# Range of weight units whose low-part split GpSimd shares with VectorE, and the length of the GpSimd unit loop

A Trainium2 kernel in raw Bass, reviewed for correctness before it was run.

## The reference

~~~python
import jax, jax.numpy as jnp
from jax import lax
import numpy as np
import math
D_MODEL = 1024
BATCH = 1
SEQ = 256
DEPTH = 1
CHUNK = 64
EXPAND = 2
E_A = EXPAND * D_MODEL // 2
E_B = EXPAND * D_MODEL // 2
A_GROUPS = 8
A_BLOCK = 128
B_GROUPS = 8
CONV_WIDTH = 31
PLE_DIM = 256
NORM_EPS = 1e-6
LN_EPS = 1e-5
N_IN = 3 * E_A + 3 * E_B + 2 * D_MODEL
SPLIT_IDX = [E_A, 2 * E_A, 3 * E_A, 3 * E_A + E_B, 3 * E_A + 2 * E_B,
             3 * E_A + 3 * E_B, 3 * E_A + 3 * E_B + D_MODEL]
def _rmsnorm(x, g):
    xf = x.astype(jnp.float32)
    y = xf * lax.rsqrt(jnp.mean(xf * xf, axis=-1, keepdims=True) + NORM_EPS)
    return (y * g.astype(jnp.float32)).astype(x.dtype)
def _normalize(x):
    xf = x.astype(jnp.float32)
    mu = jnp.mean(xf, axis=-1, keepdims=True)
    var = jnp.mean(jnp.square(xf - mu), axis=-1, keepdims=True)
    return (xf - mu) * lax.rsqrt(var + LN_EPS)
def _chunk_causal_mask():
    c = jnp.arange(A_BLOCK) // CHUNK
    return c[:, None] >= c[None, :]
def _spatial_gating_branch(u, v, z, ln_g, ln_b, ws, bs):
    b_, s_, _ = v.shape
    v = (_normalize(v) * ln_g.astype(jnp.float32) + ln_b.astype(jnp.float32)).astype(u.dtype)
    ws = jnp.where(_chunk_causal_mask()[None], ws, jnp.zeros_like(ws))
    vb = v.reshape(b_, s_ // A_BLOCK, A_BLOCK, A_GROUPS, E_A // A_GROUPS)
    mixed = jnp.einsum('gij,bnjgc->bnigc', ws, vb) + bs.T[:, :, None]
    mixed = mixed.reshape(b_, s_, E_A)
    return u * mixed * jax.nn.silu(z)
def _conformer_conv_branch(a, a_gate, z, conv_w, conv_b, gn_g, gn_b):
    h = a * jax.nn.sigmoid(a_gate)
    h = lax.conv_general_dilated(
        h, conv_w[:, None, :].astype(h.dtype), window_strides=(1,),
        padding=[(CONV_WIDTH - 1, 0)], dimension_numbers=('NWC', 'WIO', 'NWC'),
        feature_group_count=E_B) + conv_b
    b_, s_, _ = h.shape
    hn = _normalize(h.reshape(b_, s_, B_GROUPS, E_B // B_GROUPS)).reshape(b_, s_, E_B)
    hn = (hn * gn_g.astype(jnp.float32) + gn_b.astype(jnp.float32)).astype(a.dtype)
    return jax.nn.silu(hn) * jax.nn.silu(z)
def first_inputs(seed: int = 0) -> dict:
    key = jax.random.key(seed)
    ks = jax.random.split(key, 20)
    f32 = jnp.float32
    nrm = lambda k, shape, scale: jax.random.normal(k, shape, f32) * scale
    return {
        "x": nrm(ks[0], (BATCH, SEQ, D_MODEL), 1.0),
        "p": nrm(ks[1], (DEPTH, BATCH, SEQ, PLE_DIM), 1.0),
        "norm_g": 1.0 + nrm(ks[2], (DEPTH, D_MODEL), 0.05),
        "w_in": nrm(ks[3], (DEPTH, D_MODEL, N_IN), D_MODEL ** -0.5),
        "b_in": nrm(ks[4], (DEPTH, N_IN), 0.02),
        "a_ln_g": 1.0 + nrm(ks[5], (DEPTH, E_A), 0.05),
        "a_ln_b": nrm(ks[6], (DEPTH, E_A), 0.02),
        "a_ws": nrm(ks[7], (DEPTH, A_GROUPS, A_BLOCK, A_BLOCK), A_BLOCK ** -0.5),
        "a_bs": 1.0 + nrm(ks[8], (DEPTH, A_GROUPS, A_BLOCK), 0.1),
        "b_conv_w": nrm(ks[9], (DEPTH, CONV_WIDTH, E_B), CONV_WIDTH ** -0.5),
        "b_conv_b": nrm(ks[10], (DEPTH, E_B), 0.02),
        "b_gn_g": 1.0 + nrm(ks[11], (DEPTH, E_B), 0.05),
        "b_gn_b": nrm(ks[12], (DEPTH, E_B), 0.02),
        "w_pa": nrm(ks[13], (DEPTH, E_A, D_MODEL), E_A ** -0.5),
        "w_pb": nrm(ks[14], (DEPTH, E_B, D_MODEL), E_B ** -0.5),
        "w_out": nrm(ks[15], (DEPTH, D_MODEL, D_MODEL), D_MODEL ** -0.5),
        "ple_norm_g": 1.0 + nrm(ks[16], (DEPTH, D_MODEL), 0.05),
        "w_ple_gate": nrm(ks[17], (DEPTH, D_MODEL, D_MODEL), D_MODEL ** -0.5),
        "w_ple": nrm(ks[18], (DEPTH, PLE_DIM, D_MODEL), PLE_DIM ** -0.5),
        "final_g": 1.0 + nrm(ks[19], (D_MODEL,), 0.05),
    }
def first_block(x, p, norm_g, w_in, b_in, a_ln_g, a_ln_b, a_ws, a_bs, b_conv_w, b_conv_b,
              b_gn_g, b_gn_b, w_pa, w_pb, w_out, ple_norm_g, w_ple_gate, w_ple, final_g):
    for i in range(DEPTH):
        h = _rmsnorm(x, norm_g[i])
        proj = jnp.einsum('bsd,dn->bsn', h, w_in[i]) + b_in[i]
        u, v, za, ab, ab_gate, zb, g_a, g_b = jnp.split(proj, SPLIT_IDX, axis=-1)
        y_a = _spatial_gating_branch(jax.nn.gelu(u), jax.nn.gelu(v), za,
                                     a_ln_g[i], a_ln_b[i], a_ws[i], a_bs[i])
        y_b = _conformer_conv_branch(ab, ab_gate, zb, b_conv_w[i], b_conv_b[i],
                                     b_gn_g[i], b_gn_b[i])
        merged = (jax.nn.sigmoid(g_a) * jnp.einsum('bse,ed->bsd', y_a, w_pa[i])
                  + jax.nn.sigmoid(g_b) * jnp.einsum('bse,ed->bsd', y_b, w_pb[i]))
        x = x + jnp.einsum('bsd,de->bse', merged, w_out[i])
        ple_gate = jax.nn.sigmoid(jnp.einsum('bsd,de->bse', _rmsnorm(x, ple_norm_g[i]), w_ple_gate[i]))
        x = x + ple_gate * jnp.einsum('bsk,kd->bsd', p[i], w_ple[i])
    return _rmsnorm(x, final_g)
HEAD_DIM = 64
N_HEADS_A = 8
N_HEADS_B = 8
D_A = N_HEADS_A * HEAD_DIM
D_B = N_HEADS_B * HEAD_DIM
N_IDX_HEADS = 8
IDX_DIM = 64
D_RNN = 512
N_RNN_BLOCKS = 8
RNN_BLOCK = D_RNN // N_RNN_BLOCKS
CONV_WIDTH_2 = 4
LRU_C = 8.0
D_FF = 4 * D_MODEL
MOBA_BLOCK = 256
MOBA_TOPK = 3
DSA_MAX_TOPK = 256
Q_BLOCK = 128
N_BUCKETS = 32
MAX_DISTANCE = 128
N_BRANCHES = 3
N_ATTN_HEADS = N_HEADS_A + N_HEADS_B
EPS = 1e-6
NEG = -1e30
IN_SPLITS = (D_A, D_A, D_A,
             D_B, D_B, D_B,
             N_IDX_HEADS * IDX_DIM,
             IDX_DIM,
             N_IDX_HEADS,
             D_RNN, D_RNN,
             N_BRANCHES * D_MODEL)
D_IN = sum(IN_SPLITS)
IN_OFFSETS = tuple(int(o) for o in np.cumsum(IN_SPLITS)[:-1])
def rms_norm(x, g):
    xf = x.astype(jnp.float32)
    y = xf * lax.rsqrt(jnp.mean(xf * xf, axis=-1, keepdims=True) + EPS)
    return (y * g.astype(jnp.float32)).astype(x.dtype)
def t5_bucket(dist):
    n = jnp.maximum(dist, 0)
    max_exact = N_BUCKETS // 2
    nf = jnp.maximum(n, 1).astype(jnp.float32)
    large = max_exact + (jnp.log(nf / max_exact) / math.log(MAX_DISTANCE / max_exact)
                         * (N_BUCKETS - max_exact)).astype(jnp.int32)
    large = jnp.minimum(large, N_BUCKETS - 1)
    return jnp.where(n < max_exact, n, large)
def moba_attention(q, k, v, bias_tab):
    B, S, H, dh = q.shape
    nb = -(-S // MOBA_BLOCK)
    pad = nb * MOBA_BLOCK - S
    kp = jnp.pad(k, ((0, 0), (0, pad), (0, 0), (0, 0)))
    vp = jnp.pad(v, ((0, 0), (0, pad), (0, 0), (0, 0)))
    kblk = kp.reshape(B, nb, MOBA_BLOCK, H, dh).transpose(0, 3, 1, 2, 4)
    vblk = vp.reshape(B, nb, MOBA_BLOCK, H, dh).transpose(0, 3, 1, 2, 4)
    kmean = jnp.mean(kblk, axis=3)
    n_sel = min(MOBA_TOPK, nb)
    scale = dh ** -0.5
    b_ix = jnp.arange(B)[:, None, None, None]
    h_ix = jnp.arange(H)[None, None, :, None]
    blk_ids = jnp.arange(nb)
    bias_t = bias_tab.T
    def one_block(qb):
        t0 = qb * Q_BLOCK
        cur = t0 // MOBA_BLOCK
        t = t0 + jnp.arange(Q_BLOCK)
        qq = lax.dynamic_slice_in_dim(q, t0, Q_BLOCK, axis=1)
        gate = jnp.einsum('bqhd,bhnd->bqhn', qq, kmean).astype(jnp.float32)
        gate = jnp.where(blk_ids < cur, gate, NEG)
        _, sel = lax.top_k(gate, n_sel)
        sel_ok = sel < cur
        kg = kblk[b_ix, h_ix, sel]
        vg = vblk[b_ix, h_ix, sel]
        s_past = jnp.einsum('bqhd,bqhnkd->bqhnk', qq, kg).astype(jnp.float32) * scale
        pos_past = sel[..., None] * MOBA_BLOCK + jnp.arange(MOBA_BLOCK)
        bias_past = bias_t[h_ix[..., None], t5_bucket(t[None, :, None, None, None] - pos_past)]
        s_past = jnp.where(sel_ok[..., None], s_past + bias_past, NEG)
        k_own = lax.dynamic_slice_in_dim(kp, cur * MOBA_BLOCK, MOBA_BLOCK, axis=1)
        v_own = lax.dynamic_slice_in_dim(vp, cur * MOBA_BLOCK, MOBA_BLOCK, axis=1)
        rel = t[:, None] - (cur * MOBA_BLOCK + jnp.arange(MOBA_BLOCK))[None, :]
        bias_own = bias_tab[t5_bucket(rel)].transpose(0, 2, 1)[None]
        s_own = jnp.einsum('bqhd,bkhd->bqhk', qq, k_own).astype(jnp.float32) * scale + bias_own
        s_own = jnp.where((rel >= 0)[None, :, None, :], s_own, NEG)
        logits = jnp.concatenate([s_past.reshape(B, Q_BLOCK, H, n_sel * MOBA_BLOCK), s_own], axis=-1)
        p = jax.nn.softmax(logits, axis=-1).astype(v.dtype)
        p_past = p[..., :n_sel * MOBA_BLOCK].reshape(B, Q_BLOCK, H, n_sel, MOBA_BLOCK)
        p_own = p[..., n_sel * MOBA_BLOCK:]
        return (jnp.einsum('bqhnk,bqhnkd->bqhd', p_past, vg)
                + jnp.einsum('bqhk,bkhd->bqhd', p_own, v_own))
    out = lax.map(one_block, jnp.arange(S // Q_BLOCK))
    return out.transpose(1, 0, 2, 3, 4).reshape(B, S, H * dh)
def dsa_attention(q, k, v, qi, ki, wi, bias_tab):
    B, S, H, dh = q.shape
    n_keep = min(DSA_MAX_TOPK, S // 4)
    scale = dh ** -0.5
    idx_scale = (N_IDX_HEADS ** -0.5) * (IDX_DIM ** -0.5)
    s_all = jnp.arange(S)
    def one_block(qb):
        t0 = qb * Q_BLOCK
        t = t0 + jnp.arange(Q_BLOCK)
        qq = lax.dynamic_slice_in_dim(q, t0, Q_BLOCK, axis=1)
        qiq = lax.dynamic_slice_in_dim(qi, t0, Q_BLOCK, axis=1)
        wq = lax.dynamic_slice_in_dim(wi, t0, Q_BLOCK, axis=1)
        dots = jnp.einsum('bqhd,bsd->bqhs', qiq, ki)
        score = jnp.einsum('bqh,bqhs->bqs', wq, jax.nn.relu(dots)).astype(jnp.float32) * idx_scale
        score = jnp.where((s_all[None, :] <= t[:, None])[None], score, NEG)
        _, idx = lax.top_k(score, n_keep)
        ok = idx <= t[None, :, None]
        kg = jax.vmap(lambda kk, ii: kk[ii])(k, idx)
        vg = jax.vmap(lambda vv, ii: vv[ii])(v, idx)
        bias = bias_tab[t5_bucket(t[None, :, None] - idx)].transpose(0, 1, 3, 2)
        logits = jnp.einsum('bqhd,bqkhd->bqhk', qq, kg).astype(jnp.float32) * scale + bias
        logits = jnp.where(ok[:, :, None, :], logits, NEG)
        p = jax.nn.softmax(logits, axis=-1).astype(v.dtype)
        return jnp.einsum('bqhk,bqkhd->bqhd', p, vg)
    out = lax.map(one_block, jnp.arange(S // Q_BLOCK))
    return out.transpose(1, 0, 2, 3, 4).reshape(B, S, H * dh)
def causal_depthwise_conv(x, w, b):
    S = x.shape[1]
    xp = jnp.pad(x, ((0, 0), (CONV_WIDTH_2 - 1, 0), (0, 0)))
    y = b
    for i in range(CONV_WIDTH_2):
        y = y + w[i] * xp[:, i:i + S]
    return y
def rg_lru(x, w_r, b_r, w_i, b_i, lam):
    B, S, C = x.shape
    xb = x.reshape(B, S, N_RNN_BLOCKS, RNN_BLOCK)
    r = jax.nn.sigmoid(jnp.einsum('bsnc,ncd->bsnd', xb, w_r).reshape(B, S, C) + b_r)
    i = jax.nn.sigmoid(jnp.einsum('bsnc,ncd->bsnd', xb, w_i).reshape(B, S, C) + b_i)
    log_a = -LRU_C * r.astype(jnp.float32) * jax.nn.softplus(-lam.astype(jnp.float32))
    a = jnp.exp(log_a)
    u = jnp.sqrt(-jnp.expm1(2.0 * log_a)) * (i * x).astype(jnp.float32)
    def combine(left, right):
        a1, b1 = left
        a2, b2 = right
        return a1 * a2, a2 * b1 + b2
    _, h = lax.associative_scan(combine, (a, u), axis=1)
    return h.astype(x.dtype)
def token_mixer(xn, w_in, conv_w, conv_b, w_r, b_r, w_i, b_i, lam, w_pa, w_pb, w_pc, w_o, rel_bias):
    B, S, _ = xn.shape
    proj = xn @ w_in
    (qa, ka, va, qb, kb, vb, qi, ki, wi, xc, yc, gates) = jnp.split(proj, IN_OFFSETS, axis=-1)
    heads_a = lambda z: z.reshape(B, S, N_HEADS_A, HEAD_DIM)
    heads_b = lambda z: z.reshape(B, S, N_HEADS_B, HEAD_DIM)
    y_a = moba_attention(heads_a(qa), heads_a(ka), heads_a(va), rel_bias[:, :N_HEADS_A])
    y_b = dsa_attention(heads_b(qb), heads_b(kb), heads_b(vb),
                        qi.reshape(B, S, N_IDX_HEADS, IDX_DIM), ki, wi, rel_bias[:, N_HEADS_A:])
    y_c = rg_lru(causal_depthwise_conv(xc, conv_w, conv_b), w_r, b_r, w_i, b_i, lam) * jax.nn.gelu(yc)
    g = jax.nn.sigmoid(gates).reshape(B, S, N_BRANCHES, D_MODEL)
    merged = g[:, :, 0] * (y_a @ w_pa) + g[:, :, 1] * (y_b @ w_pb) + g[:, :, 2] * (y_c @ w_pc)
    return merged @ w_o
def squared_relu_mlp(xn, w_up, w_down):
    return jnp.square(jax.nn.relu(xn @ w_up)) @ w_down
def second_inputs(seed: int = 0) -> dict:
    key = jax.random.key(seed)
    ks = jax.random.split(key, 20)
    f32 = jnp.float32
    nrm = lambda k, shape, s: jax.random.normal(k, shape, f32) * s
    u = jax.random.uniform(ks[10], (DEPTH, D_RNN), f32, minval=0.9, maxval=0.999)
    a = u ** (1.0 / LRU_C)
    lam = jnp.log(a) - jnp.log1p(-a)
    return {
        "x": nrm(ks[0], (BATCH, SEQ, D_MODEL), 1.0),
        "rel_bias": nrm(ks[1], (N_BUCKETS, N_ATTN_HEADS), 0.5),
        "norm_mix_g": 1.0 + nrm(ks[2], (DEPTH, D_MODEL), 0.05),
        "w_in": nrm(ks[3], (DEPTH, D_MODEL, D_IN), D_MODEL ** -0.5),
        "conv_w": nrm(ks[4], (DEPTH, CONV_WIDTH_2, D_RNN), CONV_WIDTH_2 ** -0.5),
        "conv_b": nrm(ks[5], (DEPTH, D_RNN), 0.02),
        "w_r": nrm(ks[6], (DEPTH, N_RNN_BLOCKS, RNN_BLOCK, RNN_BLOCK), RNN_BLOCK ** -0.5),
        "b_r": nrm(ks[7], (DEPTH, D_RNN), 0.1),
        "w_i": nrm(ks[8], (DEPTH, N_RNN_BLOCKS, RNN_BLOCK, RNN_BLOCK), RNN_BLOCK ** -0.5),
        "b_i": nrm(ks[9], (DEPTH, D_RNN), 0.1),
        "lru_lambda": lam,
        "w_pa": nrm(ks[11], (DEPTH, D_A, D_MODEL), D_A ** -0.5),
        "w_pb": nrm(ks[12], (DEPTH, D_B, D_MODEL), D_B ** -0.5),
        "w_pc": nrm(ks[13], (DEPTH, D_RNN, D_MODEL), D_RNN ** -0.5),
        "w_o": nrm(ks[14], (DEPTH, D_MODEL, D_MODEL), D_MODEL ** -0.5),
        "norm_mlp_g": 1.0 + nrm(ks[15], (DEPTH, D_MODEL), 0.05),
        "w_up": nrm(ks[16], (DEPTH, D_MODEL, D_FF), D_MODEL ** -0.5),
        "w_down": nrm(ks[17], (DEPTH, D_FF, D_MODEL), D_FF ** -0.5),
        "final_norm_g": 1.0 + nrm(ks[18], (D_MODEL,), 0.05),
    }
def second_block(x, rel_bias, norm_mix_g, w_in, conv_w, conv_b, w_r, b_r, w_i, b_i, lru_lambda,
              w_pa, w_pb, w_pc, w_o, norm_mlp_g, w_up, w_down, final_norm_g):
    for l in range(DEPTH):
        x = x + token_mixer(rms_norm(x, norm_mix_g[l]), w_in[l], conv_w[l], conv_b[l],
                            w_r[l], b_r[l], w_i[l], b_i[l], lru_lambda[l],
                            w_pa[l], w_pb[l], w_pc[l], w_o[l], rel_bias)
        x = x + squared_relu_mlp(rms_norm(x, norm_mlp_g[l]), w_up[l], w_down[l])
    return rms_norm(x, final_norm_g)
def setup_inputs(seed=0):
    out = dict(first_inputs(seed))
    for name, value in second_inputs(seed + 1).items():
        if name != "x":
            out[name + "_2"] = value
    return out
def reference(
    x, p, norm_g, w_in, b_in, a_ln_g, a_ln_b, a_ws, a_bs, b_conv_w, b_conv_b, b_gn_g, b_gn_b,
    w_pa, w_pb, w_out, ple_norm_g, w_ple_gate, w_ple, final_g, rel_bias_2, norm_mix_g_2, w_in_2,
    conv_w_2, conv_b_2, w_r_2, b_r_2, w_i_2, b_i_2, lru_lambda_2, w_pa_2, w_pb_2, w_pc_2, w_o_2,
    norm_mlp_g_2, w_up_2, w_down_2, final_norm_g_2,
):
    x = first_block(
        x, p, norm_g, w_in, b_in, a_ln_g, a_ln_b, a_ws, a_bs, b_conv_w, b_conv_b, b_gn_g,
        b_gn_b, w_pa, w_pb, w_out, ple_norm_g, w_ple_gate, w_ple, final_g,
    )
    return second_block(
        x, rel_bias_2, norm_mix_g_2, w_in_2, conv_w_2, conv_b_2, w_r_2, b_r_2, w_i_2, b_i_2,
        lru_lambda_2, w_pa_2, w_pb_2, w_pc_2, w_o_2, norm_mlp_g_2, w_up_2, w_down_2,
        final_norm_g_2,
    )
_drawn_inputs = setup_inputs
def setup_inputs(seed=0):
    import zlib
    import numpy as np
    out = dict(_drawn_inputs(seed))
    spreads = {}
    factors = {'b_in': 3.315,
     'a_ln_g': 3.936,
     'a_ln_b': 6.404,
     'b_conv_b': 4.24,
     'b_gn_g': 3.392,
     'b_gn_b': 6.577,
     'ple_norm_g': 9.977,
     'b_r_2': 8.0,
     'b_i_2': 7.289,
     'a_bs': 2.895}
    for name, (base, spread) in spreads.items():
        noise = np.random.default_rng([zlib.crc32(name.encode()), seed]).standard_normal(out[name].shape)
        drawn = base * np.exp(spread * noise) if base else spread * noise
        out[name] = __import__('jax').numpy.asarray(drawn.astype(out[name].dtype))
    for name, factor in factors.items():
        out[name] = (out[name] * factor).astype(out[name].dtype)
    return out
~~~

## The kernel before

This version passed the check below.

Parts that the change does not touch are left out, as marked.

~~~python
import numpy as np
import concourse.bass as bass
from concourse import mybir
from contextlib import ExitStack
F32 = mybir.dt.float32
F32R = mybir.dt.float32r
ALU = mybir.AluOpType
ACT = mybir.ActivationFunctionType
P = 128
S = 256
D = 1024
KD = D // P
NR = S // P
TAPS = 31
PAD = TAPS - 1
TAPS2 = 4
DH = 64
HEADS = 8
KEEP = 64
NT = 4
FF = 4096
BW = 384
COPIES = P // (2 * HEADS)
NEG = -1e30
TAKEN = -3e38
EPS = 1e-6
LN_EPS = 1e-5
IDX_SCALE = (HEADS ** -0.5) * (DH ** -0.5)
UW = 2048
SLOTS = 3
LRU_C = 8.0
C_BIN, C_NORM, C_CONVB, C_GNG, C_GNB, C_PLE, C_FIN, C_MIX = 0, 64, 72, 80, 88, 96, 104, 112
D_MLP, D_CW2, D_CB2, D_BR, D_BI, D_LAM, D_LNG, D_LNB = 0, 8, 24, 28, 32, 36, 40, 48
def plan_units():
    units = []
    for j in range(4):
        units += [("ab", j), ("ag", j)]
    for kind, n in (("v", 4), ("u", 4), ("za", 4), ("zb", 4), ("ga", 4), ("gb", 4), ("pa", 4), ("pb", 4),
                    ("ple", 1), ("out", 4), ("ple2", 1), ("gate", 4), ("qi", 2), ("ki", 1), ("xc", 2),
                    ("yc", 2), ("kb", 2), ("qb", 2), ("vb", 2), ("qa", 2), ("ka", 2), ("va", 2),
                    ("g2", 12), ("pc2", 2), ("pb2", 2), ("pa2", 2), ("wo", 4), ("up", 1)):
        units += [(kind, j) for j in range(n)]
    for j in range(15):
        units += [("up", j + 1), ("down", j)]
    return units + [("down", 15)]
UNITS = plan_units()
FIRST = {}
for _c, (_kind, _j) in enumerate(UNITS):
    if _j == 0:
        FIRST[_kind] = _c
ACT_DRAINS = ("ab", "ag", "v", "u", "za", "zb", "ga", "gb", "up")
DVE_DRAINS = ("pa", "pb", "out", "gate", "qi", "ki", "xc", "yc", "kb", "qb", "vb", "qa", "ka", "va", "g2",
              "pc2", "pb2", "pa2", "wo")
TAPS_A_STEP = 9
GN_AT = 22
POOL_WORDS = 1024
SHARED_END = 64
IDX_AT = 54
TOP_AT = 58
LRU_AT = 58
HEAD_AT = 64
ALONE_FROM, ALONE_END = 3, FIRST["gb"]
UP0 = FIRST["up"]
LOOP0 = UP0 + 1
LOOP_PAIRS = 15
PAIRS_A_TURN = 3
def shared(c):
    return c < SHARED_END and UNITS[c][0] not in ("ki", "ple", "ple2")
def pool_alone(c):
    return ALONE_FROM <= c < ALONE_END
def pool_count(c):
    return sum(shared(b) * (1 + pool_alone(b)) for b in range(c + 1))
def lo_count(c):
    return sum(not pool_alone(b) for b in range(c + 1))
def drained_count(c):
    kinds = ACT_DRAINS if UNITS[c][0] in ACT_DRAINS else DVE_DRAINS
    return sum(k in kinds for k, _ in UNITS[:c + 1])
def block_program(nc, I, onehot, causal, scratch, out):
    ctx = ExitStack()
    with ctx:
        def sb(name, shape, dt=F32):
            return ctx.enter_context(nc.sbuf_tensor("s_" + name, shape, dt))
        def sem(name):
            return ctx.enter_context(nc.semaphore(name))
        raw = sb("raw", [P, SLOTS, UW])
        whi = sb("whi", [P, SLOTS, UW], F32R)
        wlo = sb("wlo", [P, SLOTS, UW], F32R)
        a_hi, a_lo = sb("a_hi", [P, KD, S], F32R), sb("a_lo", [P, KD, S], F32R)
        b_hi, b_lo = sb("b_hi", [P, KD, S], F32R), sb("b_lo", [P, KD, S], F32R)
        c_hi, c_lo = sb("c_hi", [P, NT, S], F32R), sb("c_lo", [P, NT, S], F32R)
        xT = sb("xT", [P, KD, S])
        abc = sb("abc", [P, 3 * UW])
        x_rows = abc[:, 0:UW].rearrange("p (r n) -> p r n", r=NR)
        v_rows = x_rows
        mix = abc[:, 0:UW].rearrange("p (t s) -> p t s", t=KD)
        gate_a = mix
        xn = abc[:, UW:2 * UW].rearrange("p (t s) -> p t s", t=KD)
        u_act = abc[:, UW:2 * UW].rearrange("p (t s) -> p t s", t=KD)
        gate_b = u_act
        conv = abc[:, 2 * UW:3 * UW].rearrange("p (t s) -> p t s", t=KD)
        sq1 = conv
        gates2 = abc[:, :].rearrange("p (t s) -> p t s", t=3 * KD)
        xcc = abc[:, 0:1024].rearrange("p (t s) -> p t s", t=NT)
        lru_r = abc[:, 1024:2048].rearrange("p (t s) -> p t s", t=NT)
        lru_i = abc[:, 2048:3072].rearrange("p (t s) -> p t s", t=NT)
        lru_a = abc[:, 3072:4096].rearrange("p (t s) -> p t s", t=NT)
        lru_b = abc[:, 4096:5120].rearrange("p (t s) -> p t s", t=NT)
        y_rows = abc[:, 0:UW].rearrange("p (r n) -> p r n", r=NR)
        y_sq = abc[:, UW:UW + D]
        reg_d = sb("reg_d", [P, KD * (S + PAD)])
        h_pad = reg_d[:, :].rearrange("p (t s) -> p t s", t=KD)
        sq2 = reg_d[:, 0:UW].rearrange("p (t s) -> p t s", t=KD)
        qi = reg_d[:, 0:1024].rearrange("p (t s) -> p t s", t=NT)
        ki = reg_d[:, 1024:1280]
        score = reg_d[:, 1280:1664]
        keep = reg_d[:, 1664:2048]
        z = [reg_d[:, 0:384], reg_d[:, 384:768]]
        reg_e = sb("reg_e", [P, UW])
        ws_rows = reg_e[:, 0:1024].rearrange("p (g j) -> p g j", g=KD)
        z_b = reg_e[:, :].rearrange("p (t s) -> p t s", t=KD)
        w_gates = reg_e[:, 0:1024].rearrange("p (w t m) -> p w t m", w=2, t=NT)
        causal_sb = reg_e[:, 1024:1408]
        onehot_sb = reg_e[0:32, 1408:1792]
        relb_sb = reg_e[0:32, 1792:1808]
        heads_sb = reg_e[0:32, 1808:1808 + P]
        qa = reg_e[:, 0:1024].rearrange("p (t s) -> p t s", t=NT)
        ka = reg_e[:, 1024:2048].rearrange("p (t s) -> p t s", t=NT)
        x4_rows = reg_e[:, :].rearrange("p (r n) -> p r n", r=NR)
        reg_f = sb("reg_f", [P, UW])
        bias_v = reg_f[0:1, 0:1024]
        p_rows = reg_f[:, 1024:1536].rearrange("p (r k) -> p r k", r=NR)
        merged = reg_f[:, :].rearrange("p (t s) -> p t s", t=KD)
        qb = reg_f[:, 0:1024].rearrange("p (t s) -> p t s", t=NT)
        kb = reg_f[:, 1024:2048].rearrange("p (t s) -> p t s", t=NT)
        relu_t = [reg_f[:, 0:384], reg_f[:, 384:768]]
        reg_w = sb("reg_w", [P, UW])
        wsT = reg_w[:, 0:1024].rearrange("p (g i) -> p g i", g=KD)
        gn_sq = reg_w[:, 0:1024].rearrange("p (t s) -> p t s", t=NT)
        bs_bc = reg_w[:, 1024:2048].rearrange("p (g i) -> p g i", g=KD)
        va = reg_w[:, 0:1024].rearrange("p (r n) -> p r n", r=NR)
        vb = reg_w[:, 1024:2048].rearrange("p (r n) -> p r n", r=NR)
        fin_bc = reg_w[:, 0:1024]
        tmp = sb("tmp", [P, 3, 2 * S])
        vec_rows = tmp[:, 0, :].rearrange("p (a b) -> p a b", a=4)
        reg_s = sb("reg_s", [P, 3476])
        yc = reg_s[:, 0:1024].rearrange("p (t s) -> p t s", t=NT)
        xc = reg_s[:, 1024:2060].rearrange("p (t s) -> p t s", t=NT)
        pT = [reg_s[:, 1024:1408], reg_s[:, 1408:1792]]
        bias_t = reg_s[:, 2060:3084].rearrange("p (b h s) -> p b h s", b=2, h=2)
        rv_sb = reg_s[:, 2060:2444]
        bkm = [reg_s[:, 3084:3468], reg_d[:, 768:1152]]
        ident = sb("ident", [P, P])
        ones = sb("ones", [P, P])
        o128 = sb("o128", [P, P])
        o1024 = sb("o1024", [P, P])
        sel_var = sb("sel_var", [P, NT, NT])
        sel_bc = sb("sel_bc", [NT, NT, P])
        vec = sb("vec", [P, 120])
        w_conv = sb("w_conv", [P, TAPS * KD])
        vec2 = sb("vec2", [P, 56])
        fm = sb("fm", [P, KD])
        r_bc = sb("r_bc", [P, S])
        r8_bc = sb("r8_bc", [P, S])
        r2_bc = sb("r2_bc", [P, S])
        r3_bc = sb("r3_bc", [P, S])
        r_col = sb("r_col", [P, NR])
        wi = sb("wi", [P, NR, HEADS])
        top8 = sb("top8", [P, NR, HEADS])
        ssq = sb("ssq", [P, NR])
        rinv = sb("rinv", [P, NR])
        rstd = sb("rstd", [P, NR])
        diag = tmp[:, 1, 0:S].rearrange("p (r n) -> p r n", r=NR)
        table_probe = sb("table_probe", [1, 1])
        bn = sb("bn", [P, NR, 4, 6])
        mv = sb("mv", [P, NR, 2])
        gs, gr = r2_bc[0:NT, :], r8_bc[0:NT, :]
        sp = sb("sp", [P, 8, NT])
        mx = sb("mx", [P, 16, NR])
        nmx = sb("nmx", [P, 16, NR])
        rs = sb("rs", [P, 16, NR])
        rr = sb("rr", [P, 16, NR])
        U = [ctx.enter_context(nc.psum_tensor(f"unit{i}", [P, 512], F32)) for i in range(SLOTS)]
        M = [ctx.enter_context(nc.psum_tensor(f"misc{i}", [P, 512], F32)) for i in range(5)]
        names = """loaded0 loaded1 loaded2 ki_loaded x_loaded0 x_loaded1 vec_loaded vec2_loaded early_loaded
            late_loaded consts hi_ready lo_ready multiplied act_drained dve_drained vchain achain
            ssq_ready rinv_ready rstd_ready diag_ready rbc_ready xn_ready vecs_T vecs_ready in_hi
            in_lo xT_raw xT_raw_ready pT_ready pT_hi pT_lo wsT_ready wsT_sb rowsum_mm bs_ready
            h_ready tap conv_mean d_ready gsq_ready gvar_ready gstd_ready grcp_ready gbc_ready
            hn_ready silu_ready yb_ready stats_v vvar_ready vstd_ready vn_ready mixed y_a ya_hi
            ya_lo yb_hi yb_lo mg_hi mg_lo x1_hi x1_lo sq_ready ms_ready r1_std gate_sig x2_ready
            b2_hi b2_lo sq12 ms2_ready s2_std s3_pre s3_std rb_ready rcol_T rcol_ready gfree dots
            relu_done sc_step bias_rows_T rv_ready heads_ready sq_summed y_mm pool_lo_ready scratch_stored
            bias_loaded0 bias_loaded1 xcc_ready ri_ready ri_act lru_act lru_dve yc_act g_act
            km_ready bkm_ready s_mm z_ready exp_done p_ready t_mm pT_copied pv_mm o_hi o_lo yc_hi
            yc_lo m2_hi m2_lo x4_hi x4_lo x4T x4_copied r4_ssq r4_ready sq_up h_hi h_lo fin_y
            fin_ssq fin_inv fin_std fin_out stored bias_reloaded0 bias_reloaded1 mg_added km_step
            mx_ready x3_ready u_gated mix_ready lam_abs lam_exp lam_ready""".split()
        sems = {n: sem(n) for n in names}
        loaded = [sems["loaded0"], sems["loaded1"], sems["loaded2"]]
        bias_loaded = [sems["bias_loaded0"], sems["bias_loaded1"]]
        bias_reloaded = [sems["bias_reloaded0"], sems["bias_reloaded1"]]
        Sm = sems
        block = ctx.enter_context(nc.Block())
        def unit_words(c):
            kind = UNITS[c][0]
            return {"ple": 1024, "ple2": 1024}.get(kind, UW)
        def ring_view(ring, c):
            kind = UNITS[c][0]
            if kind == "ki":
                return ring[:, c % SLOTS, :].rearrange("p (k n) -> p k n", k=KD)[:, :, 0:136]
            return ring[:, c % SLOTS, 0:unit_words(c)]
        off1 = {"u": 0, "v": 1024, "za": 2048, "ab": 3072, "ag": 4096, "zb": 5120, "ga": 6144, "gb": 7168}
        off2 = {"qa": 0, "ka": 512, "va": 1024, "qb": 1536, "kb": 2048, "vb": 2560, "qi": 3072, "ki": 3584,
                "wi": 3648, "xc": 3656, "yc": 4168, "g2": 4680}
        w1 = I["w_in"][0].rearrange("(k p) n -> p k n", p=P)
        w2 = I["w_in_2"][0].rearrange("(k p) n -> p k n", p=P)
        def unit_source(c):
            kind, j = UNITS[c]
            if kind in off1:
                return w1[:, :, off1[kind] + S * j:off1[kind] + S * (j + 1)]
            if kind in off2:
                return w2[:, :, off2[kind] + S * j:off2[kind] + S * (j + 1)]
            if kind in ("ple", "ple2"):
                h = 512 * (kind == "ple2")
                return I["w_ple"][0].rearrange("(k p) n -> p k n", p=P)[:, :, h:h + 512]
            if kind in ("pa2", "pb2", "pc2"):
                w = I["w_" + kind[:2] + "_2"][0].rearrange("(k p) n -> p k n", p=P)
                return w[:, :, 512 * j:512 * (j + 1)]
            w = I[{"pa": "w_pa", "pb": "w_pb", "out": "w_out", "gate": "w_ple_gate", "wo": "w_o_2",
                   "up": "w_up_2"}[kind]][0].rearrange("(k p) n -> p k n", p=P)
            return w[:, :, S * j:S * (j + 1)]
        w_up = I["w_up_2"][0].rearrange("(k p) n -> p k n", p=P)
        w_down = I["w_down_2"][0].rearrange("(j k p) n -> p j k n", p=P, k=2)
        def slot3(ring, slot, k):
            return ring[:, slot, :].rearrange("p (k n) -> p k n", k=k)
        def load_bias(eng, pair):
            head0 = HEADS + 2 * pair if pair < 4 else 2 * (pair - 4)
            src = bass.AP(tensor=scratch.tensor, offset=head0 * P * BW + P - 1,
                          ap=[[BW - 1, P], [P * BW, 2], [1, S]])
            done = bias_loaded[pair] if pair < 2 else bias_reloaded[pair % 2]
            eng.dma_start(bias_t[:, pair % 2, :, :], src).then_inc(done, 16)
        def wait_bias(eng, pair):
            if pair < 2:
                eng.wait_ge(bias_loaded[pair], 16)
            else:
                eng.wait_ge(bias_reloaded[pair % 2], 16 * (pair // 2))
        def rows(name):
            return I[name].rearrange("a (t p) -> (a t) p", p=P) if len(I[name].shape) == 2 else \
                I[name].rearrange("(t p) -> t p", p=P)
        vector_loads = [(0, C_BIN, rows("b_in")), (0, C_NORM, rows("norm_g")), (0, C_CONVB, rows("b_conv_b")),
                 (0, C_GNG, rows("b_gn_g")), (0, C_GNB, rows("b_gn_b")), (0, C_PLE, rows("ple_norm_g")),
                 (0, C_FIN, rows("final_g")), (0, C_MIX, rows("norm_mix_g_2"))]
        cw = I["b_conv_w"][0].rearrange("k (t p) -> (k t) p", p=P)
        vector_loads += [(1, 0, cw[0:P]), (2, 0, cw[P:TAPS * KD])]
        vector_loads += [(3, D_MLP, rows("norm_mlp_g_2")),
                  (3, D_CW2, I["conv_w_2"][0].rearrange("k (t p) -> (k t) p", p=P)),
                  (3, D_CB2, rows("conv_b_2")), (3, D_BR, rows("b_r_2")), (3, D_BI, rows("b_i_2")),
                  (3, D_LAM, rows("lru_lambda_2")), (3, D_LNG, rows("a_ln_g")), (3, D_LNB, rows("a_ln_b"))]
        @block.sync
        def _(sy):
            for r in range(NR):
                sy.dma_start(x_rows[:, r, :], I["x"][0].rearrange("(r p) d -> r p d", p=P)[r]
                             ).then_inc(Sm[f"x_loaded{r}"], 16)
            def load(c):
                if c >= SLOTS:
                    sy.wait_ge(Sm["lo_ready"], lo_count(c - SLOTS))
                    if shared(c - SLOTS):
                        sy.wait_ge(Sm["pool_lo_ready"], pool_count(c - SLOTS))
                kind, j = UNITS[c]
                k = {"ple": 2, "ple2": 2, "pa2": 4, "pb2": 4, "pc2": 4}.get(kind, KD)
                if kind == "ki":
                    dst = slot3(raw, c % SLOTS, KD)
                    for half in range(2):
                        sy.dma_start(dst[:, :, 64 * half:64 * half + 64],
                                     w2[:, :, off2["ki"]:off2["ki"] + 64]).then_inc(Sm["ki_loaded"], 16)
                    sy.dma_start(dst[:, :, 128:136],
                                 w2[:, :, off2["wi"]:off2["wi"] + 8]).then_inc(loaded[c % SLOTS], 16)
                    return
                dst = raw[:, c % SLOTS, 0:unit_words(c)].rearrange("p (k n) -> p k n", k=k)
                sy.dma_start(dst, unit_source(c)).then_inc(loaded[c % SLOTS], 16)
            for c in range(LOOP0):
                load(c)
                if c == 0:
                    for tile, r0, src in vector_loads:
                        sy.dma_start(vec_rows[r0:r0 + src.shape[0], tile, :], src
                                     ).then_inc(Sm["vec2_loaded" if tile else "vec_loaded"], 16)
                if c == 1:
                    sy.dma_start(ws_rows, I["a_ws"][0].rearrange("g i j -> i g j")).then_inc(Sm["early_loaded"], 16)
                    sy.dma_start(bs_bc, I["a_bs"][0].partition_broadcast(P)).then_inc(Sm["early_loaded"], 16)
                    sy.dma_start(bias_v, I["b_in"][:, 1024:2048]).then_inc(Sm["early_loaded"], 16)
                    sy.dma_start(p_rows, I["p"][0, 0].rearrange("(r p) k -> p r k", p=P)
                                 ).then_inc(Sm["early_loaded"], 16)
                if c == FIRST["pb"] + 1:
                    sy.wait_ge(Sm["yb_ready"], 4)
                    sy.dma_start(causal_sb, causal).then_inc(Sm["late_loaded"], 16)
                    sy.dma_start(onehot_sb, onehot).then_inc(Sm["late_loaded"], 16)
                    sy.dma_start(relb_sb, I["rel_bias_2"]).then_inc(Sm["late_loaded"], 16)
                    sy.wait_ge(Sm["gfree"], 1)
                    for w, name in enumerate(("w_r_2", "w_i_2")):
                        for half in range(2):
                            sy.dma_start(w_gates[64 * half:64 * half + 64, w, :, 64 * half:64 * half + 64],
                                         I[name][0].rearrange("(t h) c d -> h c t d", h=2)[half]
                                         ).then_inc(Sm["late_loaded"], 16)
                if c == FIRST["wo"]:
                    sy.wait_ge(Sm["pv_mm"], 2 * HEADS)
                    sy.dma_start(fin_bc, I["final_norm_g_2"].partition_broadcast(P)).then_inc(Sm["late_loaded"], 16)
                if c == FIRST["gate"]:
                    sy.wait_ge(Sm["rv_ready"], 2)
                    sy.dma_start(scratch, rv_sb.rearrange("p (a u) -> p a u", a=1).to_broadcast([P, P // COPIES, BW])
                                 ).then_inc(Sm["scratch_stored"], 16)
                    sy.wait_ge(Sm["scratch_stored"], 16)
                if c == FIRST["gate"] + 1:
                    load_bias(sy, 0)
                    load_bias(sy, 1)
            with sy.Fori(0, LOOP_PAIRS // PAIRS_A_TURN) as i:
                for q in range(PAIRS_A_TURN):
                    for half in range(2):
                        c = LOOP0 + 2 * q + half
                        sy.wait_ge(Sm["lo_ready"], 6 * i + lo_count(c - SLOTS))
                        if half == 0:
                            src = w_up[:, :, bass.ds(S * PAIRS_A_TURN * i + S * (q + 1), S)]
                            dst = slot3(raw, c % SLOTS, KD)
                        else:
                            src = w_down[:, bass.ds(PAIRS_A_TURN * i + q, 1), :, :].rearrange("p a k n -> p (a k) n")
                            dst = slot3(raw, c % SLOTS, 2)
                        sy.dma_start(dst, src).then_inc(loaded[c % SLOTS], 16)
            c = LOOP0 + 2 * LOOP_PAIRS
            sy.wait_ge(Sm["lo_ready"], lo_count(c - SLOTS))
            sy.dma_start(slot3(raw, c % SLOTS, 2), w_down[:, FF // S - 1, :, :]).then_inc(loaded[c % SLOTS], 16)
            for n in range(2 * NR):
                r, cols = n // 2, slice(512 * (n % 2), 512 * (n % 2) + 512)
                sy.wait_ge(Sm["fin_out"], n + 1)
                sy.dma_start(out[0].rearrange("(r p) d -> r p d", p=P)[r][:, cols], y_rows[:, r, cols]
                             ).then_inc(Sm["stored"], 16)
            sy.wait_ge(Sm["stored"], 16 * 2 * NR)
        @block.gpsimd
        def _(gp):
            for t, val in ((ident, 0.0), (ones, 1.0), (o128, 1.0 / P), (o1024, 1.0 / D)):
                gp.memset(t[:, :], val).then_inc(Sm["consts"], 1)
            gp.memset(sel_var[:, :, :], 0.0).then_inc(Sm["consts"], 1)
            gp.memset(sel_bc[:, :, :], 0.0).then_inc(Sm["consts"], 1)
            gp.wait_ge(Sm["consts"], 6)
            gp.affine_select(out=ident[:, :], in_=ident[:, :], compare_op=ALU.not_equal, fill=1.0, base=0,
                             pattern=[[-1, P]], channel_multiplier=1).then_inc(Sm["consts"], 1)
            gp.affine_select(out=sel_var[:, :, :], in_=sel_var[:, :, :], compare_op=ALU.not_equal, fill=1.0 / P,
                             base=0, pattern=[[1, NT], [-1, NT]], channel_multiplier=0).then_inc(Sm["consts"], 1)
            gp.affine_select(out=sel_bc[:, :, :], in_=sel_bc[:, :, :], compare_op=ALU.not_equal, fill=1.0, base=0,
                             pattern=[[-1, NT], [0, P]], channel_multiplier=1).then_inc(Sm["consts"], 1)
            gp.memset(h_pad[:, :, 0:PAD], 0.0).then_inc(Sm["h_ready"], 1)
            for c in range(SHARED_END):
                if c == FIRST["pa"] + 4:
                    gp.wait_ge(Sm["yb_ready"], 4)
                    gp.memset(w_gates, 0.0).then_inc(Sm["gfree"], 1)
                if shared(c):
                    gp.wait_ge(Sm["hi_ready"], c + 1)
                    for w0 in (0, POOL_WORDS) if pool_alone(c) else (POOL_WORDS,):
                        cols = slice(w0, w0 + POOL_WORDS)
                        gp.tensor_tensor(wlo[:, c % SLOTS, cols], raw[:, c % SLOTS, cols],
                                         whi[:, c % SLOTS, cols].bitcast(F32), ALU.subtract
                                         ).then_inc(Sm["pool_lo_ready"], 1)
                if FIRST["out"] + 2 < c <= FIRST["out"] + 5:
                    n = c - FIRST["out"] - 2
                    gp.wait_ge(Sm["sq_ready"], n + 1)
                    if n > 1:
                        gp.wait_ge(Sm["sq_summed"], n - 1)
                    gp.tensor_tensor(sq1[:, 0:2, :], sq1[:, 0:2, :], sq1[:, 2 * n:2 * n + 2, :], ALU.add
                                     ).then_inc(Sm["sq_summed"], 1)
                if c < 2:
                    continue
                kind, j = UNITS[c - 2]
                if kind == "ag":
                    gp.wait_ge(Sm["act_drained"], c - 1)
                    a, g = (2 * j) % 3, (2 * j + 1) % 3
                    gp.tensor_tensor(h_pad[:, 2 * j:2 * j + 2, PAD:PAD + S],
                                     tmp[:, a, :].rearrange("p (t s) -> p t s", t=2),
                                     tmp[:, g, :].rearrange("p (t s) -> p t s", t=2), ALU.mult
                                     ).then_inc(Sm["h_ready"], 1)
                elif kind == "za":
                    gp.wait_ge(Sm["act_drained"], c - 1)
                    gp.tensor_tensor(u_act[:, 2 * j:2 * j + 2, :], u_act[:, 2 * j:2 * j + 2, :],
                                     tmp[:, (8 + j) % 3, :].rearrange("p (t s) -> p t s", t=2), ALU.mult
                                     ).then_inc(Sm["u_gated"], 1)
            gp.wait_ge(Sm["km_ready"], 2)
            for h in range(HEADS):
                wait_bias(gp, h // 2)
                if h >= 2:
                    gp.wait_ge(Sm["z_ready"], h - 1)
                bt = bias_t[:, (h // 2) % 2, h % 2, :]
                gp.tensor_tensor(bkm[h % 2][:, 0:S], bt, keep[:, 0:S], ALU.add).then_inc(Sm["bkm_ready"], 1)
                gp.tensor_tensor(bkm[h % 2][:, S:S + P], bt[:, P:S], keep[:, S:S + P], ALU.add
                                 ).then_inc(Sm["bkm_ready"], 1)
                if h % 2:
                    pair = h // 2 + 2
                    gp.wait_ge(Sm["bkm_ready"], 2 * (h + 1))
                    load_bias(gp, pair)
            for pair in range(6, 8):
                gp.wait_ge(Sm["z_ready"], 2 * (pair - 1))
                load_bias(gp, pair)
        @block.scalar
        def _(act):
            chain = [0]
            def link(ins):
                chain[0] += 1
                ins.then_inc(Sm["achain"], 1)
                act.wait_ge(Sm["achain"], chain[0])
            act.wait_ge(Sm["consts"], 9)
            act.activation(table_probe[:, :], ones[0:1, 0:1], ACT.Sqrt)
            def hi(c):
                act.wait_ge(loaded[c % SLOTS], 16 * (c // SLOTS + 1))
                if UNITS[c][0] == "ki":
                    act.wait_ge(Sm["ki_loaded"], 32)
                if c >= SLOTS:
                    act.wait_ge(Sm["multiplied"], c - SLOTS + 1)
                act.activation(ring_view(whi, c), ring_view(raw, c), ACT.Copy).then_inc(Sm["hi_ready"], 1)
            for r in range(NR):
                act.wait_ge(Sm[f"x_loaded{r}"], 16)
                act.activation(abc[:, 2 * UW + D * r:2 * UW + D * (r + 1)], x_rows[:, r, :], ACT.Square,
                               accum_out=ssq[:, r:r + 1]).then_inc(Sm["ssq_ready"], 1)
            act.wait_ge(Sm["rinv_ready"], 1)
            act.activation(rstd[:, :], rinv[:, :], ACT.Sqrt).then_inc(Sm["rstd_ready"], 1)
            hi(0)
            for k in range(KD):
                act.wait_ge(Sm["xn_ready"], k + 1)
                act.activation(a_hi[:, k, :], xn[:, k, :], ACT.Copy).then_inc(Sm["in_hi"], 1)
            hi(1)
            def drain_tiles(c, dst, func, col):
                act.wait_ge(Sm["multiplied"], c + 1)
                for n in range(2):
                    ins = act.activation(dst(n), U[c % SLOTS][:, S * n:S * n + S], func,
                                         bias=vec[:, col + n:col + n + 1])
                ins.then_inc(Sm["act_drained"], 1)
            def tmp_tile(slot):
                return lambda n: tmp[:, slot, S * n:S * n + S]
            tmp_use = [0]
            def take_tmp():
                n = tmp_use[0]
                tmp_use[0] += 1
                if 3 <= n < 11:
                    act.wait_ge(Sm["h_ready"], (n - 3) // 2 + 2)
                elif n >= 11:
                    act.wait_ge(Sm["u_gated"], n - 10)
                return n % 3
            def gn_square(b):
                act.wait_ge(Sm["d_ready"], 2 * (b + 1))
                act.activation(gn_sq, conv[:, 4 * b:4 * b + 4, :], ACT.Square).then_inc(Sm["gsq_ready"], 1)
            def gn_std(b):
                act.wait_ge(Sm["gvar_ready"], b + 1)
                act.activation(gs, M[2][0:NT, 0:S], ACT.Sqrt, bias=LN_EPS).then_inc(Sm["gstd_ready"], 1)
            def gn_silu(b):
                act.wait_ge(Sm["hn_ready"], 2 * (b + 1))
                for t in range(4 * b, 4 * b + 4):
                    act.activation(conv[:, t, :], conv[:, t, :], ACT.Silu, bias=vec[:, C_GNB + t:C_GNB + t + 1],
                                   scale=vec[:, C_GNG + t:C_GNG + t + 1]).then_inc(Sm["silu_ready"], 1)
            for c in range(1, FIRST["pa"] + 1):
                kind, j = UNITS[c - 1]
                col = C_BIN + off1[kind] // P + 2 * j
                hi(c + 1)
                if c == 1:
                    act.wait_ge(Sm["vecs_ready"], 4)
                if kind == "ab":
                    drain_tiles(c - 1, tmp_tile(take_tmp()), ACT.Identity, col)
                elif kind == "ag":
                    drain_tiles(c - 1, tmp_tile(take_tmp()), ACT.Sigmoid, col)
                elif kind == "v":
                    act.wait_ge(Sm["multiplied"], c)
                    if j == 0:
                        act.wait_ge(Sm["xT_raw"], 4)
                    act.activation(v_rows[:, :, S * j:S * j + S],
                                   U[(c - 1) % SLOTS][:, :].rearrange("p (r s) -> p r s", r=NR),
                                   ACT.Gelu_apprx_tanh).then_inc(Sm["act_drained"], 1)
                elif kind == "u":
                    drain_tiles(c - 1, lambda n, j=j: u_act[:, 2 * j + n, :], ACT.Gelu_apprx_tanh, col)
                elif kind == "za":
                    drain_tiles(c - 1, tmp_tile(take_tmp()), ACT.Silu, col)
                elif kind == "zb":
                    if j == 0:
                        act.wait_ge(Sm["wsT_ready"], 2)
                    drain_tiles(c - 1, lambda n, j=j: z_b[:, 2 * j + n, :], ACT.Silu, col)
                elif kind == "ga":
                    act.wait_ge(Sm["ya_lo"], j + 1)
                    drain_tiles(c - 1, lambda n, j=j: gate_a[:, 2 * j + n, :], ACT.Sigmoid, col)
                elif kind == "gb":
                    act.wait_ge(Sm["y_a"], j + 1)
                    drain_tiles(c - 1, lambda n, j=j: gate_b[:, 2 * j + n, :], ACT.Sigmoid, col)
                if c == 2:
                    act.wait_ge(Sm["pT_ready"], 1)
                    act.activation(c_hi[:, 0:2, :], M[4][:, :].rearrange("p (k s) -> p k s", k=2), ACT.Copy
                                   ).then_inc(Sm["pT_hi"], 1)
                if c == 7:
                    for h in range(2):
                        act.wait_ge(Sm["wsT_ready"], h + 1)
                        ins = act.activation(wsT[:, 4 * h:4 * h + 4, :],
                                             M[h][:, :].rearrange("p (g i) -> p g i", g=4), ACT.Copy)
                        ins.then_inc(Sm["wsT_sb"], 1)
                if c == FIRST["u"] + 1:
                    act.wait_ge(Sm["vvar_ready"], 1)
                    act.activation(rstd[:, :], rinv[:, :], ACT.Sqrt).then_inc(Sm["vstd_ready"], 1)
                if kind == "zb":
                    act.wait_ge(Sm["y_a"], j + 1)
                    act.activation(b_hi[:, 2 * j:2 * j + 2, :], mix[:, 2 * j:2 * j + 2, :], ACT.Copy
                                   ).then_inc(Sm["ya_hi"], 1)
                if c == GN_AT + 1:
                    gn_square(0)
                if c == GN_AT + 2:
                    gn_std(0)
# ... lines 506 to 536 left out
            act.activation(sp[:, 1, :], sp[:, 0, :], ACT.Exp, scale=-1.0).then_inc(Sm["lam_exp"], 1)
            hi(FIRST["gate"] + 1)
            act.wait_ge(Sm["ms_ready"], 1)
            act.activation(r3_bc[:, :], M[4][:, 0:S], ACT.Sqrt, bias=EPS).then_inc(Sm["r1_std"], 1)
            for j in range(4):
                c = FIRST["gate"] + j
                act.wait_ge(Sm["dve_drained"], drained_count(c))
                act.activation(tmp[:, j % 3, :], tmp[:, j % 3, :], ACT.Sigmoid).then_inc(Sm["gate_sig"], 1)
# ... lines 545 to 689 left out
        def _(ve):
# ... lines 691 to 916 left out
            ve.tensor_scalar(sp[:, 7, :], sp[:, 6, :], -LRU_C, None, ALU.mult).then_inc(Sm["lam_ready"], 1)
            lo(FIRST["gate"] + 1)
            ve.wait_ge(Sm["r1_std"], 1)
            link(ve.reciprocal(r_bc[:, :], r3_bc[:, :]))
            for j in range(4):
                c = FIRST["gate"] + j
                bc = r_bc[:, :].rearrange("p (a s) -> p a s", a=1).to_broadcast([P, 2, S])
                ve.wait_ge(Sm["multiplied"], c + 1)
# ... lines 925 to 1210 left out
        def _(pe):
# ... lines 1212 to 1398 left out
            def mean_square():
# ... lines 1400 to 1403 left out
                ins.then_inc(Sm["ms_ready"], 1)
            arriving([FIRST["gate"]], a_hi, a_lo, arrival("x1_hi", "x1_lo"), between=mean_square)
            for j in range(1, 4):
                columns(FIRST["gate"] + j, a_hi, a_lo)
            pe.wait_ge(Sm["r1_std"], 1)
            for j in range(4):
# ... lines 1410 to 1570 left out
_INS = ["x", "p", "norm_g", "w_in", "b_in", "a_ln_g", "a_ln_b", "a_ws", "a_bs", "b_conv_w", "b_conv_b", "b_gn_g",
# ... lines 1572 to 1585 left out
def kernel(**inputs):
# ... lines 1587 to 1592 left out
    aps = {n: nc.dram_tensor(n, a.shape, mybir.dt.from_np(a.dtype), kind="ExternalInput").ap()
           for n, a in arrays.items()}
    scratch = nc.dram_tensor("bias_by_distance", [P, P // COPIES, BW], F32).ap()
    out = nc.dram_tensor("out", [1, S, D], F32, kind="ExternalOutput").ap()
# ... lines 1597 to 1600 left out
~~~

## The change

The kernel splits each streamed weight unit into a float32r high part and a low remainder, and GpSimd computes some of the remainders. The change ends GpSimd's share at unit 28, where its solo stretch ends, so VectorE does whole remainders from the `gb` units on. The GpSimd loop keeps running up to the `gate` units, because it also clears `w_gates` and adds up the squares for the second norm. After that loop GpSimd goes straight on to the attention bias and mask sums.

~~~diff
--- before.py
+++ after.py
@@ -53,9 +53,9 @@
               "pc2", "pb2", "pa2", "wo")
 TAPS_A_STEP = 9
 GN_AT = 22
 POOL_WORDS = 1024
-SHARED_END = 64
+SHARED_END = 28
 IDX_AT = 54
 TOP_AT = 58
 LRU_AT = 58
 HEAD_AT = 64
@@ -346,9 +346,9 @@
                              base=0, pattern=[[1, NT], [-1, NT]], channel_multiplier=0).then_inc(Sm["consts"], 1)
             gp.affine_select(out=sel_bc[:, :, :], in_=sel_bc[:, :, :], compare_op=ALU.not_equal, fill=1.0, base=0,
                              pattern=[[-1, NT], [0, P]], channel_multiplier=1).then_inc(Sm["consts"], 1)
             gp.memset(h_pad[:, :, 0:PAD], 0.0).then_inc(Sm["h_ready"], 1)
-            for c in range(SHARED_END):
+            for c in range(FIRST["gate"]):
                 if c == FIRST["pa"] + 4:
                     gp.wait_ge(Sm["yb_ready"], 4)
                     gp.memset(w_gates, 0.0).then_inc(Sm["gfree"], 1)
                 if shared(c):
~~~

## The check

The check is the build for the chip, then a run in the instruction-level simulator with its race detector on. The run must end, and the outputs must be finite and agree with the reference within bounds. The ways it can end:

A. it passes
B. a data race: two accesses to the same memory (SBUF, PSUM or DRAM) that nothing orders, a PSUM bank conflict among them
C. a semaphore race: a wait that different increments can meet, or an increment or clear that is not ordered with a wait and can change what the wait sees
D. deadlock or hang: instructions wait on each other for ever, whether the build finds the cycle, the simulator stops, or the run times out
E. NaN or inf turns up in an output or on the way
F. wrong values: finite, but they differ from the reference by more than the check allows
G. a read of memory that was never written or still holds another tile's data, or an access out of bounds
H. the build refuses the kernel: no space, an operand or instruction that the hardware rules do not allow, or a check of the builder such as low-precision accumulation
I. the chip stops the program with an error

## The review, before the run

**Unit numbers.** From `plan_units()`: ab/ag 0–7, v 8, u 12, za 16, zb 20, ga 24, gb 28, pa 32, pb 36, ple 40, out 41–44, ple2 45, gate 46, qi 50, ki 52. So `ALONE_END` is 28, equal to the new `SHARED_END`, and `range(FIRST["gate"])` gives c = 0..45.

**Low-part split.**
- `pool_alone` is unchanged, so `lo_count` is unchanged, including the values used in the `Fori`.
- `pool_count` now ends at 3·1 + 25·2 = 53. GpSimd issues exactly that many `pool_lo_ready` increments for c = 0..27.
- In `load(c)`, units 31 and up test `shared(c - SLOTS)`, now false, and wait on `lo_ready` alone. That is right if VectorE's `lo` takes the whole unit when `shared` is false. `lo` is not shown, but the ki, ple and up/down units already needed that path.
- Reuse of a `wlo` slot across the change of writer (unit 25 by GpSimd, unit 28 by VectorE) is ordered. `hi(28)` waits for `multiplied` to reach 26, and the low part needs `hi_ready` of 28.

**Other work in the GpSimd loop.**
- `h_pad` products: the last `ag` is unit 7, so c = 9. Gated `u_act`: the last `za` is unit 19, so c = 21. Both are in range.
- `w_gates` memset: c = `FIRST["pa"] + 4` = 36, in range. It waits `yb_ready` ≥ 4, which covers the `z_b` readers of `reg_e`. Losing the earlier `hi_ready` waits only lets it run sooner.
- Squares: `if FIRST["out"] + 2 < c <= FIRST["out"] + 5` means c = 44, 45, 46, with `n` = 1, 2, 3. The new loop stops at c = 45, so the trip with `n` = 3 never runs. The old `range(64)` included it.

**The missing trip.** Trip `n` = 3 waits `sq_ready` ≥ 4 and `sq_summed` ≥ 2, adds `sq1[:, 6:8, :]` into `sq1[:, 0:2, :]`, and makes the third increment of `sq_summed`. No other visible line makes that increment. The semaphore now ends at 2.

The consumer is `mean_square()` on TensorE, whose body is left out. It feeds `M[4]` and increments `ms_ready`. The old version passed with the race detector on, so TensorE's read of the summed tiles had to be ordered after the third add. The natural wait is `sq_summed` ≥ 3, which can no longer be met.

From there the stall spreads:
- TensorE stops inside `arriving([FIRST["gate"]], ..., between=mean_square)`.
- ScalarE stops at `act.wait_ge(Sm["ms_ready"], 1)`, so `r1_std` is never raised.
- VectorE stops at `ve.wait_ge(Sm["r1_std"], 1)`.
- SP runs out of free ring slots, since `lo_ready` no longer advances.
- GpSimd has left the loop and waits on `km_ready` ≥ 2, which needs the engines above.

The Trainium skill's page "Debugging Trainium Hangs" names unsatisfiable semaphore waits as a cause of kernel hangs, and this is one. If the hidden wait asked for less than 3, the mean square would lack two of eight tiles and the values would be wrong. That would leave the third add of the old version unordered against its reader, so it is unlikely.

**After the loop.** GpSimd waits `km_ready` ≥ 2 before it writes `bkm`. `bkm[1]` overlaps `qi` and `ki`, whose last readers feed the scores that `keep` comes from. The bias tiles have their own semaphores. Dropping the later low-part work removes no needed order here.

**Shapes, dtypes, numerics.** No operand shape or dtype in the shown code changes. The subtraction is the same, on another engine.

Least trust: the loop bound `range(FIRST["gate"])` against the condition `c <= FIRST["out"] + 5`.

Chances: A 3%, B 2%, C 1%, D 90%, E 1%, F 2%, G 0.5%, H 0.5%, I 0%.

Forecast: D

## The result

The version deadlocked.

~~~text
DeadlockException: Deadlock detected!
simulate(): machine quiescent with 9 timeline(s) still parked — deadlock:
  core 0 I-218: parked on SemWait { wait: SyncWait { sync_type: semaphore, id: 112, ant_name: Some("lo_ready"), wait_mode: sem_ge_imm, wait_value: Some(24), wait_reg: None }, receive_overhead_ns: 0 }
  core 0 I-2242: parked on SemWait { wait: SyncWait { sync_type: semaphore, id: 165, ant_name: Some("r1_std"), wait_mode: sem_ge_imm, wait_value: Some(1), wait_reg: None }, receive_overhead_ns: 7 }
  core 0 I-2244: parked on DeviceAcquire { device: Engine { engine: DVE, component: WAIT_STAGE }, role: OTHER, parts: DeviceParts { mask: 65535, mode: 0 } }
  core 0 I-503: parked on SemWait { wait: SyncWait { sync_type: semaphore, id: 198, ant_name: Some("km_ready"), wait_mode: sem_ge_imm, wait_value: Some(2), wait_reg: None }, receive_overhead_ns: 8 }
  core 0 I-5534: parked on SemWait { wait: SyncWait { sync_type: semaphore, id: 185, ant_name: Some("sq_summed"), wait_mode: sem_ge_imm, wait_value: Some(3), wait_reg: None }, receive_overhead_ns: 12 }
  core 0 I-8739: parked on DeviceAcquire { device: Engine { engine: Activation, component: WAIT_STAGE }, role: OTHER, parts: DeviceParts { mask: 65535, mode: 0 } }
  core 0 I-890: parked on SemWait { wait: SyncWait { sync_type: semaphore, id: 164, ant_name: Some("ms_ready"), wait_mode: sem_ge_imm, wait_value: Some(1), wait_reg: None }, receive_overhead_ns: 8 }
  core 0 I-892: parked on DeviceAcquire { device: Engine { engine: Activation, component: WAIT_STAGE }, role: OTHER, parts: DeviceParts { mask: 65535, mode: 0 } }
  core 0 I-894: parked on DeviceAcquire { device: Engine { engine: Activation, component: WAIT_STAGE }, role: OTHER, parts: DeviceParts { mask: 65535, mode: 0 } }
  The program has branches, so an instruction said to be still to come may never run.
  Core 0: PE is stuck at I-5534 (EventSemaphore, just before kernel.py:1403): sq_summed (Sem185) is 2 and must be >= 3. Everything found on this core that adds to it has run; PL I-501 (TensorTensor, kernel.py:366) is the last in program order.
  Core 0: PL is stuck at I-503 (EventSemaphore, just before kernel.py:389): km_ready (Sem198) is 0 and must be >= 2. DVE I-2516 (TensorScalarPtr, kernel.py:1076) would add 2, but comes 154 instructions after I-2242, where DVE is stuck.
  Core 0: ACT is stuck at I-890 (Activation, kernel.py:540): ms_ready (Sem164) is 0 and must be >= 1. PE I-5536 (Matmult, kernel.py:1403) would add 1, but comes 2 instructions after I-5534, where PE is stuck.
[cut]
~~~

## The repair

A later version passed the same check. Against the failing version:

~~~diff
--- before.py
+++ after.py
@@ -341,19 +341,19 @@
             gp.memset(sel_bc[:, :, :], 0.0).then_inc(Sm["consts"], 1)
             gp.wait_ge(Sm["consts"], 6)
             gp.affine_select(out=ident[:, :], in_=ident[:, :], compare_op=ALU.not_equal, fill=1.0, base=0,
                              pattern=[[-1, P]], channel_multiplier=1).then_inc(Sm["consts"], 1)
             gp.affine_select(out=sel_var[:, :, :], in_=sel_var[:, :, :], compare_op=ALU.not_equal, fill=1.0 / P,
                              base=0, pattern=[[1, NT], [-1, NT]], channel_multiplier=0).then_inc(Sm["consts"], 1)
             gp.affine_select(out=sel_bc[:, :, :], in_=sel_bc[:, :, :], compare_op=ALU.not_equal, fill=1.0, base=0,
                              pattern=[[-1, NT], [0, P]], channel_multiplier=1).then_inc(Sm["consts"], 1)
             gp.memset(h_pad[:, :, 0:PAD], 0.0).then_inc(Sm["h_ready"], 1)
-            for c in range(FIRST["gate"]):
+            for c in range(FIRST["gate"] + 1):
                 if c == FIRST["pa"] + 4:
                     gp.wait_ge(Sm["yb_ready"], 4)
                     gp.memset(w_gates, 0.0).then_inc(Sm["gfree"], 1)
                 if shared(c):
                     gp.wait_ge(Sm["hi_ready"], c + 1)
                     for w0 in (0, POOL_WORDS) if pool_alone(c) else (POOL_WORDS,):
                         cols = slice(w0, w0 + POOL_WORDS)
                         gp.tensor_tensor(wlo[:, c % SLOTS, cols], raw[:, c % SLOTS, cols],
                                          whi[:, c % SLOTS, cols].bitcast(F32), ALU.subtract
~~~

## Why

The fault is the new bound of GpSimd's unit loop, `for c in range(FIRST["gate"]):`, set against a condition inside that loop, `if FIRST["out"] + 2 < c <= FIRST["out"] + 5:`.

By `plan_units()`, `FIRST["out"]` is 41. The four `out` units are 41 to 44, `ple2` is 45 and `FIRST["gate"]` is 46. The condition holds for c = 44, 45 and 46, so `n` is 1, 2 and 3. The loop now ends at c = 45, and the trip with `n` = 3 is never emitted.

In the passing version the same loop was `range(SHARED_END)` with `SHARED_END = 64`, so c = 46 was inside it. That one constant held both the limit of the low-part sharing and the length of the loop. The change gave the loop a bound of its own that is one trip short.

Each trip ends in `.then_inc(Sm["sq_summed"], 1)`, so the loop gives two increments. The tool says that `sq_summed` "is 2 and must be >= 3" and that every instruction found that adds to it has run. It names I-501 as the last; with only c = 44 and 45 emitted, that is the trip with `n` = 2.

The missing increment stops each engine in turn:

- TensorE stops at I-5534. The matmul I-5536, two instructions later in its code, would raise `ms_ready`.
- ScalarE has passed `hi(FIRST["gate"] + 1)` and stops at `act.wait_ge(Sm["ms_ready"], 1)`, ahead of the Sqrt that raises `r1_std`.
- VectorE has passed `lo(FIRST["gate"] + 1)` and stops at `ve.wait_ge(Sm["r1_std"], 1)`.
- SP stops on `lo_ready` ≥ 24. `lo_count` leaves out the 25 units 3 to 27, so 24 is the count through unit 48, which `load(51)` asks for. VectorE's last `lo` in the shown order was unit 47, a count of 23.
- GpSimd has left its loop and stops at `gp.wait_ge(Sm["km_ready"], 2)`. I-2516, which would raise it, comes 154 instructions after VectorE's stuck instruction.

GpSimd holds up nobody by that last wait. Its remaining code contains no add to `sq_summed`, so the root is an increment that does not exist, rather than a cycle of waits.

The repair changes one line, to `range(FIRST["gate"] + 1)`. Trip c = 46 is emitted again. It waits for `sq_ready` ≥ 4 and `sq_summed` ≥ 2, adds `sq1[:, 6:8, :]` and makes the third increment.

On that trip `shared(46)` is false and `UNITS[44]` is an `out` unit, so nothing else is emitted. The repair is a cure: it restores the missing part of the sum together with its signal. Lowering TensorE's wait to 2 would end the hang but leave two of the eight tiles out of the mean square (not run).

`SHARED_END = 28` stays in the version that passed. The shorter sharing range, the waits in `load(c)` and VectorE's whole remainders are therefore not the fault.

The body of `mean_square()` is left out above. Its wait value is known from the tool message. The runs do not show whether the shorter sharing range makes the kernel faster.

## On a chip

The fault would hang a chip as well, since no instruction in the program makes the third increment of `sq_summed` and TensorE would wait for ever. This rests on the code and on the Trainium skill's page "Debugging Trainium Hangs", which lists unsatisfiable semaphore waits among the causes of kernel hangs; no run on a chip is shown.

## The review in hindsight

The review was right about the letter and the cause. The deciding step was to evaluate the condition with numbers: it "means c = 44, 45, 46, with `n` = 1, 2, 3. The new loop stops at c = 45, so the trip with `n` = 3 never runs."

The body of `mean_square()` was not visible, so the wait value had to be inferred. The argument was that the earlier version passed with the race detector on, so TensorE's read had to be ordered after the third add, which made `sq_summed` ≥ 3 the natural wait. The tool message shows exactly that value.

The predicted stall on each engine also matches the message: TensorE on `sq_summed`, ScalarE on `ms_ready`, VectorE on `r1_std`, GpSimd on `km_ready`, SP on `lo_ready`. The review took it as likely, without seeing `lo`, that VectorE handles a whole unit when `shared` is false. The repaired version keeps `SHARED_END = 28` and passes, which bears that out.

## What to carry to other kernels

When one constant serves as both a feature's limit and a loop's bound, splitting the two means listing every conditional body in the loop and working out the largest index each needs. Compare that index with the exclusive end of `range`, above all where a condition uses `<=` or is written relative to another name. Then count the increments of each semaphore that the loop raises against the highest value anyone waits for.
